# A change to a kernel

A Trainium2 kernel in Tile. Each change is traced through the code before it is run; then its result is given, and at the end why.

## The inputs

From the reference program:

~~~python
D_MODEL = 1024
BATCH = 1
SEQ = 1024
DEPTH = 1
DEC_BATCH = 8
DEC_SEQ = 1
PAST_LEN = 2048
PAGE_SIZE = 128
MIX_WIDTH = 2 * D_MODEL
SSD_WIDTH = MIX_WIDTH // 2
SSD_HEAD_DIM = 64
SSD_HEADS = SSD_WIDTH // SSD_HEAD_DIM
SSD_GROUPS = 4
SSD_HEADS_PER_GROUP = SSD_HEADS // SSD_GROUPS
SSD_STATE = 128
SSD_CHUNK = 128
CONV_W = 4
CONV_DIM = SSD_WIDTH + 2 * SSD_GROUPS * SSD_STATE
ATT_WIDTH = MIX_WIDTH // 4
ATT_HEAD_DIM = 64
ATT_HEADS = ATT_WIDTH // ATT_HEAD_DIM
DILATED_PAIRS = ((128, 1), (512, 4), (2048, 16))
MAX_WINDOW = 2048
ATT_BLOCK = 128
ROPE_THETA = 500000.0
ROPE_DIM = ATT_HEAD_DIM // 4
MEM_LEN = 256
CROSS_WIDTH = MIX_WIDTH // 4
CROSS_HEADS = 4
CROSS_HEAD_DIM = CROSS_WIDTH // CROSS_HEADS
NORM_EPS = 1e-6
N_IN = 2 * SSD_WIDTH + 2 * SSD_GROUPS * SSD_STATE + SSD_HEADS + 4 * ATT_WIDTH + 2 * CROSS_WIDTH
kernel_name = 'hymba_ssd_dilated_swa_memxattn_step'
F32 = jnp.float32
~~~

The reference program's inputs, by name, type and shape:

~~~text
x_prompt: float32 [1, 1024, 1024]
x_sample: float32 [8, 1, 1024]
mem_prompt: float32 [1, 256, 1024]
cache_win_k: float32 [1, 8, 2048, 8, 64]
cache_win_v: float32 [1, 8, 2048, 8, 64]
cache_mem_k: float32 [1, 8, 256, 4, 128]
cache_mem_v: float32 [1, 8, 256, 4, 128]
state_conv: float32 [1, 8, 3, 2048]
state_ssm: float32 [1, 8, 16, 64, 128]
pos_sample: int32 [8, 1]
ln_g: float32 [1, 1024]
w_in: float32 [1, 1024, 6160]
conv_w: float32 [1, 4, 2048]
conv_b: float32 [1, 2048]
dt_bias: float32 [1, 16]
a_log: float32 [1, 16]
d_skip: float32 [1, 16]
ssd_norm_g: float32 [1, 1024]
mem_norm_g: float32 [1, 1024]
w_mem_kv: float32 [1, 1024, 1024]
w_out: float32 [1, 2048, 1024]
final_norm_g: float32 [1024]
~~~

## The kernel

This version passes the check below. Parts that the changes do not touch are left out, as marked.

~~~python
import math
from collections import deque
from contextlib import ExitStack
import numpy as np
import concourse.bass as bass
import concourse.tile as tile
from concourse import mybir
from concourse._compat import with_exitstack
F32 = mybir.dt.float32
F32R = mybir.dt.float32r
I32 = mybir.dt.int32
AF = mybir.ActivationFunctionType
ALU = mybir.AluOpType
AX = mybir.AxisListType
PSUM = bass.MemoryType.PSUM
DRAM = bass.MemoryType.DRAM
P = 128
D = 1024
S = 1024
NB = 8
NT = S // P
KT = D // P
TOK = S + NB
CH = TOK // 3
EPS = 1e-6
BIG = 1.0e30
HUGE = 3.0e38
C_Z, C_X, C_B, C_C, C_DT = 0, 1024, 2048, 2560, 3072
C_Q, C_K, C_V, C_GA, C_QC, C_GC = 3088, 3600, 4112, 4624, 5136, 5648
@with_exitstack
def hybrid_step(ctx: ExitStack, tc: tile.TileContext, i, o, dbg=None):
    nc = tc.nc
    PE, ACT, DVE, POOL, SP = nc.tensor, nc.scalar, nc.vector, nc.gpsimd, nc.sync
    const = ctx.enter_context(tc.tile_pool(name="const", bufs=1))
    dram = ctx.enter_context(tc.tile_pool(name="dram", bufs=1, space=DRAM))
    phase = {}
    def psum_phase(name, **bufs):
        if phase:
            phase["guard"].__exit__(None, None, None)
        phase["guard"] = tc.tile_pool(name="psum" + name, bufs=1, space=PSUM, reuse_waits="tile")
        phase["pool"], phase["bufs"] = phase["guard"].__enter__(), bufs
    def bank(tag, name):
        return phase["pool"].tile([P, 512], F32, tag=tag, name=name, bufs=phase["bufs"][tag])
    psum_phase("A", acc=4, tp=2, o=2)
    def load(name, shape, dt=F32, src=None, pool=const):
        t = pool.tile(shape, dt, tag=name, name=name)
        SP.dma_start(t, i[name] if src is None else src)
        return t
    def as32(ap):
        return ap.bitcast(F32)
    def split(h, l, src, hi=ACT, lo=POOL, mid=None):
        if hi is ACT:
            ACT.copy(h, src)
        else:
            hi.tensor_copy(h, src)
        lo.tensor_tensor(l, src, as32(h), op=ALU.subtract)
    ident = load("ident", [P, P])
    identr = const.tile([P, P], F32R, tag="identr", name="identr")
    ACT.copy(identr, ident)
    nhalf = const.tile([P, 1], F32, tag="nhalf", name="nhalf")
    POOL.memset(nhalf, -0.5)
    def rstd(out, ss, n, scale, eps):
        POOL.tensor_scalar(out, ss, scale, eps, op0=ALU.mult, op1=ALU.add)
        POOL.tensor_tensor(out, out, nhalf[:n], op=ALU.pow)
    guards = {}
    def open_pool(name, side="left"):
        guards[name] = tc.tile_pool(name=name, bufs=1, side=side, reuse_waits="tile")
        return guards[name].__enter__()
    def close_pool(*names):
        for name in names:
            guards.pop(name).__exit__(None, None, None)
# ... lines 72 to 74 left out
    def add(name, prepare, work):
        fill.append([name, prepare, work, None])
    def spend(ns):
        now[0] += ns
        for b in list(background):
            if now[0] >= b[0]:
                wait = next(b[1], None)
                if wait is None:
                    background.remove(b)
                else:
                    b[0] = now[0] + wait
# ... lines 86 to 99 left out
    def until(name):
        while name not in finished:
            if not step():
                assert name in finished, name
    def drain():
        while step():
            pass
    def drive(main, ratio):
        owed = 0.0
        for ns in main:
            owed += -ns if ns < 0 else ns * ratio
            if ns > 0:
                spend(ns)
            while owed > 0:
                ns = step()
                if not ns:
                    owed = 0.0
                owed -= ns
    def later(ns, work):
        background.append([now[0] + ns, work])
    def settle():
        while background:
            b = min(background)
            now[0] = max(now[0], b[0])
            spend(0)
    small = ctx.enter_context(tc.tile_pool(name="small", bufs=1))
    sm_ = lambda shape, tag: small.tile(shape, F32, tag=tag, name=tag)
# ... lines 127 to 129 left out
    cat_d = dram.tile([2, NT, P, 8, P], F32, tag="cat_d", name="cat_d")
    z_d = dram.tile([8, P, S], F32, tag="z_d", name="z_d")
    hp_ = open_pool("hpool", "right")
    hTh = hp_.tile([P, KT, TOK], F32R, tag="hTh", name="hTh")
    hTl = hp_.tile([P, KT, TOK], F32R, tag="hTl", name="hTl")
# ... lines 135 to 139 left out
    def wpiece(name, src, n, dst=None):
        raw = wp_.tile([P, 2, 512], F32, tag="raw", name="raw_" + name, bufs=3)
        for ap, off in src:
            SP.dma_start(raw[:, :, off:off + ap.shape[1]], ap.rearrange("(k p) n -> p k n", p=P))
        h = wp_.tile([P, 2, 512], F32R, tag="wh", name="wh_" + name, bufs=6)
        l = wp_.tile([P, 2, 512], F32R, tag="wl", name="wl_" + name, bufs=6)
        split(h[:, :, :n], l[:, :, :n], raw[:, :, :n], lo=DVE)
        return h, l
    def wslot(name, cols, w=None):
        w = i["w_in"] if w is None else w
        out = []
        for j in range(4):
            off, src = 0, []
            for c0, n in cols:
                src.append((w[256 * j:256 * j + 256, c0:c0 + n], off))
                off += n
            out.append(wpiece(f"{name}{j}", src, off))
        return out
    def tok_major(ps, slot, xh, xl, n=512):
        for kt in range(KT):
            wh, wl = (t[:, kt % 2, :n] for t in slot[kt // 2])
            a, b = xh(kt), xl(kt)
            PE.matmul(ps, lhsT=a, rhs=wh, start=(kt == 0), stop=False)
            PE.matmul(ps, lhsT=a, rhs=wl, start=False, stop=False)
            PE.matmul(ps, lhsT=b, rhs=wh, start=False, stop=(kt == KT - 1))
    def fslot(name, c0, n=P, w=None):
        raw = w2_.tile([P, KT, P], F32, tag="fraw", name="raw_" + name, bufs=2)[:, :, :n]
        SP.dma_start(raw, (i["w_in"] if w is None else w)[:, c0:c0 + n].rearrange("(k p) n -> p k n", p=P))
        h = w2_.tile([P, KT, P], F32R, tag="fwh", name="wh_" + name, bufs=2)[:, :, :n]
        l = w2_.tile([P, KT, P], F32R, tag="fwl", name="wl_" + name, bufs=2)[:, :, :n]
        split(h, l, raw)
        return h, l
    q_d = dram.tile([S, 512], F32, tag="q_d", name="q_d")
    def gain(name, pool):
        t = pool.tile([P, D], F32, tag="gain", name=name)
        SP.dma_start(t, i[name].unsqueeze(0).to_broadcast([P, D]))
        return t
    def norm_T(pool, name, src, n, g, dh, dl):
        x = pool.tile([P, D], F32, tag="x", name="x_" + name, bufs=2)[:n]
        SP.dma_start(x, src)
        xs = pool.tile([P, D], F32, tag="xs", name="xs_" + name, bufs=2)[:n]
        ss = pool.tile([P, 1], F32, tag="ss", name="ss_" + name, bufs=2)[:n]
        ACT.activation(xs, x, AF.Square, accum_out=ss)
        rs = pool.tile([P, 1], F32, tag="rs", name="rs_" + name, bufs=2)[:n]
# ... lines 184 to 193 left out
    def rope(out, x, n, c, s, eng):
        t = xp_.tile([P, 4, 8, 8], F32, tag="ropet", name="ropet", bufs=2)[:n]
        cb, sb = (v.unsqueeze(1).to_broadcast([n, 8, 8]) for v in (c, s))
        x1, x2 = x[:, :, 0:8], x[:, :, 8:16]
        eng.tensor_tensor(t[:, 0], x1, cb, op=ALU.mult)
        eng.tensor_tensor(t[:, 1], x2, sb, op=ALU.mult)
        eng.tensor_tensor(t[:, 2], x2, cb, op=ALU.mult)
        eng.tensor_tensor(t[:, 3], x1, sb, op=ALU.mult)
        eng.tensor_tensor(out[:, :, 0:8], t[:, 0], t[:, 1], op=ALU.subtract)
        eng.tensor_tensor(out[:, :, 8:16], t[:, 2], t[:, 3], op=ALU.add)
    pos = load("pos_sample", [NB, 1], I32, pool=xc_)
    inv = load("inv", [NB, 8], src=i["inv"].unsqueeze(0).to_broadcast([NB, 8]), pool=xc_)
    posf = xc_.tile([NB, 1], F32, tag="posf", name="posf")
    DVE.tensor_copy(posf, pos)
    ang = xc_.tile([NB, 8], F32, tag="ang", name="ang")
    DVE.tensor_scalar(ang, inv, posf, None, op0=ALU.mult)
    turn = xc_.tile([NB, 8], F32, tag="turn", name="turn")
    turni = xc_.tile([NB, 8], I32, tag="turni", name="turni")
# ... lines 212 to 214 left out
    red = xc_.tile([NB, 8], F32, tag="red", name="red")
# ... lines 216 to 220 left out
    for sign in (1.0, -1.0):
        over = xc_.tile([NB, 8], F32, tag=f"over{sign}", name="over")
# ... lines 223 to 225 left out
    sin_s = xc_.tile([NB, 8], F32, tag="sin_s", name="sin_s")
    cos_s = xc_.tile([NB, 8], F32, tag="cos_s", name="cos_s")
    halfpi = xc_.tile([NB, 1], F32, tag="halfpi", name="halfpi")
    POOL.memset(halfpi, math.pi / 2)
    ACT.activation(sin_s, red, AF.Sin)
    neg = xc_.tile([NB, 8], F32, tag="neg", name="neg")
# ... lines 232 to 234 left out
    def norm_chunk(T):
        cs = slice(T * P, T * P + P) if T < NT else slice(S, TOK)
        src = i["x_prompt"][cs] if T < NT else i["x_sample"]
        norm_T(xp_, f"{T}", src, cs.stop - cs.start, ln_g, hTh[:, :, cs], hTl[:, :, cs])
    norm_chunk(0)
    qs_d = dram.tile([NB, 512], F32, tag="qs_d", name="qs_d")
    for name, c0, out, row in (("q", C_Q, q_d, qs_d), ("k", C_K, o["win_k"], o["win_k_s"]), ("v", C_V, o["win_v"], o["win_v_s"])):
        slot = wslot(name, [(c0, 512)])
        for T in range(NT + 1):
            if name == "q" and T < NT:
                norm_chunk(T + 1)
            n = P if T < NT else NB
            cs = slice(T * P, T * P + n)
            ps = bank("acc", f"{name}{T}")[:n]
            tok_major(ps, slot, lambda kt: hTh[:, kt, cs], lambda kt: hTl[:, kt, cs])
            t = xp_.tile([P, 512], F32, tag="qkv", name=f"{name}sb{T}", bufs=2)[:n]
            DVE.tensor_copy(t, ps)
            if name != "v":
                c, s = (cos[:, T], sin[:, T]) if T < NT else (cos_s, sin_s)
                v = t.rearrange("p (h d) -> p h d", h=8)
                rope(v, v, n, c, s, POOL)
            SP.dma_start(out[cs] if T < NT else row, t)
    def memory_kv():
        mth = xp_.tile([P, KT, 256], F32R, tag="mth", name="mth")
        mtl = xp_.tile([P, KT, 256], F32R, tag="mtl", name="mtl")
        mem_g = gain("mem_norm_g", xp_)
        for m in range(2):
            ms = slice(m * P, (m + 1) * P)
            norm_T(xp_, f"m{m}", i["mem_prompt"][ms], P, mem_g, mth[:, :, ms], mtl[:, :, ms])
        for f in range(8):
            wh, wl = fslot(f"m{f}", P * f, w=i["w_mem_kv"])
            ps = bank("acc", f"mem{f}")[:, :256]
            for kt in range(KT):
                PE.matmul(ps, lhsT=wh[:, kt], rhs=mth[:, kt], start=(kt == 0), stop=False)
                PE.matmul(ps, lhsT=wl[:, kt], rhs=mth[:, kt], start=False, stop=False)
                PE.matmul(ps, lhsT=wh[:, kt], rhs=mtl[:, kt], start=False, stop=(kt == KT - 1))
            t = xp_.tile([P, 256], F32, tag="mkv", name=f"mkv{f}", bufs=2)
            DVE.tensor_copy(t, ps)
            SP.dma_start(o["mem_k" if f < 4 else "mem_v"][:, f % 4], t)
    memory_kv()
    close_pool("xpool", "xcpool", "wpool")
    def feature_tile(name, c0, done, m=P):
        def work(wh, wl):
            for c in range(3):
                ps = bank("acc", f"{name}_{c}")[:m, :CH]
                cs = slice(c * CH, (c + 1) * CH)
                for kt in range(KT):
                    PE.matmul(ps, lhsT=wh[:, kt], rhs=hTh[:, kt, cs], start=(kt == 0), stop=False)
                    PE.matmul(ps, lhsT=wl[:, kt], rhs=hTh[:, kt, cs], start=False, stop=False)
                    PE.matmul(ps, lhsT=wh[:, kt], rhs=hTl[:, kt, cs], start=False, stop=(kt == KT - 1))
                    if kt == KT - 1:
                        done(ps, c, cs)
                    yield 437.0
        add(name, lambda: fslot(name, c0, m), lambda slot: work(*slot))
    def gate(acc_of, kt, gs, name):
        def done(ps, c, cs):
            t = gp_.tile([P, CH], F32, tag="gt", name=f"gt_{name}{c}", bufs=2)
            g = gp_.tile([P, CH], F32, tag="gg", name=f"gg_{name}{c}", bufs=2)
            ACT.activation(t, ps, AF.Tanh, scale=0.5)
            DVE.scalar_tensor_tensor(g, t, 1.0, ps, op0=ALU.add, op1=ALU.mult)
            n = min(cs.stop, S) - cs.start
            acc = acc_of()
            v = acc[:, cs.start:cs.start + n]
            DVE.scalar_tensor_tensor(v, v, 0.5, g[:, :n], op0=ALU.mult, op1=ALU.mult)
            if n < CH:
                POOL.tensor_scalar(gs, g[:, n:], 0.5, None, op0=ALU.mult)
                SP.dma_start(cat_d[0, :, :, kt].rearrange("t p n -> p t n"), acc.rearrange("p (t n) -> p t n", n=P))
        return done
    def z_tile(f):
        zs_ = []
        def done(ps, c, cs):
            if c == 0:
                zs_.append(gp_.tile([P, S], F32, tag="z", name=f"z{f}"))
            z = zs_[0]
            t = gp_.tile([P, CH], F32, tag="gt", name=f"tz{f}{c}", bufs=2)
            ACT.activation(t, ps, AF.Tanh, scale=0.5)
            n = min(cs.stop, S) - cs.start
            DVE.scalar_tensor_tensor(z[:, cs.start:cs.start + n], t[:, :n], 1.0, ps[:, :n], op0=ALU.add, op1=ALU.mult)
            if n < CH:
                DVE.scalar_tensor_tensor(zs[:, f], t[:, n:], 1.0, ps[:, n:], op0=ALU.add, op1=ALU.mult)
                SP.dma_start(z_d[f], z)
        feature_tile(f"z{f}", C_Z + P * f, done)
    def sample_attention(b_, name, H, sets, q_rows, rows_k, rows_v, scale, new, out):
        hd, R = 512 // H, NB * H
        t_ = lambda shape, tag, bufs=1: b_.tile(shape, F32, tag=tag, name=tag + name, bufs=bufs)
        sc = t_([P, sets, NB, H], "sc")
        for b in range(NB):
            qb = t_([P, 512], "qb")
            SP.dma_start(qb, q_rows[b:b + 1].to_broadcast([P, 512]))
            for s_ in range(sets):
                kt, pr = t_([P, 512], "kt", 3), t_([P, 512], "pr", 2)
                SP.dma_start(kt, rows_k(b, s_))
                POOL.tensor_tensor(pr, kt, qb, op=ALU.mult)
                DVE.tensor_reduce(sc[:, s_, b], pr.rearrange("p (h d) -> p h d", h=H), axis=AX.X, op=ALU.add)
        yield 1300.0 * sets * NB + 4000
        W = sets * P + (NB if new else 0)
        st = t_([R, W], "st")
        for s_ in range(sets):
            tp = bank("tp", f"sT{name}{s_}")
            PE.transpose(tp[:R, :P], sc[:, s_].rearrange("p b h -> p (b h)"), ident)
            DVE.tensor_copy(st[:, s_ * P:(s_ + 1) * P], tp[:R, :P])
        if new:
# ... lines 337 to 362 left out
        tp = bank("tp", f"sP{name}")
# ... lines 364 to 371 left out
        om = [t_([P, 512], "pr", 2) for _ in range(2)]
        order = [(g, s_, c) for g in range(2) for s_ in range(sets) for c in range(4)]
        tiles = {}
        def load_v(n):
            if n < len(order):
                g, s_, c = order[n]
                tiles[n] = t_([P, 512], "kt", 3)
                SP.dma_start(tiles[n], rows_v(4 * g + c, s_))
        for n in range(3):
            load_v(n)
        yield 3000.0
        for n, (g, s_, c) in enumerate(order):
            b, rr = 4 * g + c, slice(32 * c, 32 * c + H)
            if s_ == 0 and c == 0:
                POOL.memset(om[g], 0.0)
                ob = bank("o", f"so{name}{g}")
            PE.matmul(ob[rr], lhsT=pt[:, s_, b * H:(b + 1) * H], rhs=tiles.pop(n), start=(s_ == 0),
                      stop=(s_ == sets - 1 and not new), skip_group_check=True)
            load_v(n + 3)
            if s_ == sets - 1:
                if new:
                    PE.matmul(ob[rr], lhsT=pt[:NB, sets, b * H:(b + 1) * H], rhs=vn, start=False, stop=True, skip_group_check=True)
                DVE.tensor_tensor(om[g][rr], ob[rr], hm[rr], op=ALU.mult)
            yield 1200.0
        yield 2000.0
        fo = bank("tp", f"sfo{name}")
        for g in range(2):
            for f in range(4):
                PE.matmul(fo[:, (f * 2 + g) * 4:(f * 2 + g) * 4 + 4], lhsT=om[g][:, f * P:(f + 1) * P], rhs=sb4, start=True, stop=True, skip_group_check=True)
        DVE.tensor_copy(out, fo[:, :32].rearrange("p (f b) -> p f b", b=NB))
    psum_phase("B", acc=2, sc=2, tp=2, o=2)
    wk, wv, ck, cv = (i["cache_" + n] for n in ("win_k", "win_v", "mem_k", "mem_v"))
    dil = (1, 4, 16)
    win = lambda a: lambda b, s_: a[b, 2048 - 128 * dil[s_]:2048:dil[s_]]
    ca_ = [open_pool("cacc"), open_pool("cacc01")]
    sa_ = open_pool("saw")
    later(0, sample_attention(sa_, "w", 8, 3, qs_d, win(wk), win(wv), 0.125, (o["win_k_s"], o["win_v_s"], 3.0), oAs))
    cp_ = open_pool("cpool")
    CS = 128 ** -0.5
    mkh = cp_.tile([P, 4, 256], F32R, tag="mkh", name="mkh")
    mkl = cp_.tile([P, 4, 256], F32R, tag="mkl", name="mkl")
    mvs = cp_.tile([P, 2, 4, P], F32, tag="mvs", name="mvs")
    q_c, cacc = {}, {}
    def q_tile(c):
        def done(ps, n, cs):
            if n == 0:
                q_c[c] = [cp_.tile([P, S], F32R, tag=t, name=f"{t}{c}", bufs=2) for t in ("qch", "qcl")]
            qh, ql = q_c[c]
            e = min(cs.stop, S) - cs.start
            split(qh[:, cs.start:cs.start + e], ql[:, cs.start:cs.start + e], ps[:, :e], lo=DVE)
            if e < CH:
                DVE.tensor_copy(qcs[:, c], ps[:, e:])
        feature_tile(f"qc{c}", C_QC + P * c, done)
    def cross_attention():
        units = [(c, b, t) for c in range(4) for b in range(2) for t in range(2)]
        ps, pts, N = {}, {}, len(units)
        for n in range(N + 3):
            if n < N:
                c, b, t = units[n]
                until(f"qc{c}")
                qh, ql = q_c[c]
                sc = bank("sc", f"csc{n}")
                mx = cp_.tile([P, 3, 2], F32, tag="cmx", name=f"cmx{n}", bufs=4)
                p = ps[n] = cp_.tile([P, 2, 256], F32, tag="cp", name=f"cp{n}", bufs=4)
                for k in range(2):
                    T = 4 * b + 2 * t + k
                    v, cs = sc[:, 256 * k:256 * k + 256], slice(T * P, (T + 1) * P)
                    PE.matmul(v, lhsT=qh[:, cs], rhs=mkh[:, c], start=True, stop=False)
                    PE.matmul(v, lhsT=ql[:, cs], rhs=mkh[:, c], start=False, stop=False)
                    PE.matmul(v, lhsT=qh[:, cs], rhs=mkl[:, c], start=False, stop=True)
                DVE.tensor_reduce(mx[:, 0], sc.rearrange("p (k n) -> p k n", k=2), axis=AX.X, op=ALU.max)
                DVE.tensor_scalar(mx[:, 1], mx[:, 0], -CS, None, op0=ALU.mult)
                for k in range(2):
                    ACT.activation(p[:, k], sc[:, 256 * k:256 * k + 256], AF.Exp, scale=CS, bias=mx[:, 1, k:k + 1], accum_out=mx[:, 2, k:k + 1])
                DVE.reciprocal(mx[:, 2], mx[:, 2])
                for k in range(2):
                    DVE.tensor_scalar(p[:, k], p[:, k], mx[:, 2, k:k + 1], None, op0=ALU.mult)
                yield 640.0
            if 2 <= n < N + 2:
                c, b, t = units[n - 2]
                if t == 0:
                    pts[c, b] = cp_.tile([P, 2, 512], F32, tag="cpt", name=f"cpt{c}{b}", bufs=2)
                tp = bank("tp", f"cpT{n}").rearrange("p (m q) -> p m q", m=2)
                p = ps.pop(n - 2)
                for k in range(2):
                    for m in range(2):
                        PE.transpose(tp[:, m, k * P:(k + 1) * P], p[:, k, m * P:(m + 1) * P], ident)
                ACT.copy(pts[c, b][:, :, 256 * t:256 * t + 256], tp)
                yield 436.0
            if n >= 3 and units[n - 3][2] == 1:
# ... lines 462 to 466 left out
                if b == 0:
                    cacc[c] = ca_[c < 2].tile([P, S], F32, tag="cacc", name=f"cacc{c}", bufs=2)
                ACT.copy(cacc[c][:, 512 * b:512 * b + 512], ob)
                if b == 1:
                    finished.add(f"cross{c}")
                yield 1716.0
    def sample_cross(b_):
        qc_d = dram.tile([NB, 512], F32, tag="qc_d", name="qc_d")
        tp = bank("tp", "qcT")
        for c in range(4):
            PE.transpose(tp[:NB, c * P:(c + 1) * P], qcs[:, c], ident)
        qcr = b_.tile([NB, 512], F32, tag="qcr", name="qcr")
        DVE.tensor_copy(qcr, tp[:NB])
        SP.dma_start(qc_d, qcr)
        mem = lambda a: lambda b, s_: a[b, s_ * P:(s_ + 1) * P]
        yield from sample_attention(b_, "m", 4, 2, qc_d, mem(ck), mem(cv), CS, None, oXs)
    for c in range(4):
        q_tile(c)
    sam_ = open_pool("sam")
    for f in range(8):
        t = cp_.tile([P, 256], F32, tag="mkr", name=f"mkr{f}", bufs=2)
        SP.dma_start(t, o["mem_k" if f < 4 else "mem_v"][:, f % 4])
        if f < 4:
            split(mkh[:, f], mkl[:, f], t)
        else:
            if f == 4:
                until("qc0")
            tp = bank("tp", f"mvT{f}")
            for m in range(2):
                PE.transpose(tp[:, m * P:(m + 1) * P], t[:, m * P:(m + 1) * P], ident)
            ACT.copy(mvs[:, :, f - 4], tp[:, :256].rearrange("p (m d) -> p m d", m=2))
    gates = lambda c: feature_tile(f"gc{c}", C_GC + P * c, gate(lambda: cacc[c], 4 + c, gsX[:, c], f"x{c}"))
    for c in range(2):
        gates(c)
    def b1_main():
        started = False
        for ns in cross_attention():
            yield ns
            if not started and "qc3" in finished:
                started = True
                later(0, sample_cross(sam_))
    drive(b1_main(), 1.3)
    drain()
    settle()
    close_pool("sam", "cpool", "saw", "cacc01")
    psum_phase("B2", acc=2, sc=3, tp=2, o=1)
    ap_ = open_pool("apool")
    mask1, mask3 = load("mask1", [P, 256], pool=ap_), load("mask3", [P, P], pool=ap_)
    ml_d = dram.tile([4, 96, P], F32, tag="ml_d", name="ml_d")
    w_d = dram.tile([4, 3, 2, S], F32, tag="w_d", name="w_d")
    aacc = {}
    def window_attention(hp):
        hs = slice(hp * P, (hp + 1) * P)
        big = lambda tag, dt=F32, bufs=1: ap_.tile([P, S], dt, tag=tag, name=f"{tag}_{hp}", bufs=bufs)
        q2, kk = [big(f"q2{h}", F32R) for h in range(2)], [big(f"kk{h}", F32R) for h in range(2)]
        kl = big("kl", F32R)
        win_k, win_v = o["win_k"][:, hs], o["win_v"][:, hs]
        for c in range(2):
            rows = slice(512 * c, 512 * c + 512)
            qt = ap_.tile([P, 4, 2, 64], F32, tag="qt", name=f"qt_{hp}{c}")
            kt = ap_.tile([P, 4, 2, 64], F32, tag="kt", name=f"kt_{hp}{c}")
            SP.dma_start(qt, q_d[rows, hs].rearrange("(c p) (h d) -> p c h d", p=P, h=2))
            SP.dma_start(kt, win_k[rows].rearrange("(c p) (h d) -> p c h d", p=P, h=2))
            qs4 = ap_.tile([P, 4, 4, 64], F32R, tag="qs4", name=f"qs4_{hp}{c}")
            ks4 = ap_.tile([P, 4, 2, 2, 64], F32R, tag="ks4", name=f"ks4_{hp}{c}")
            kls = ap_.tile([P, 4, 2, 64], F32R, tag="kls", name=f"kls_{hp}{c}")
            ACT.copy(qs4[:, :, 0:4:3], qt)
            DVE.tensor_tensor(qs4[:, :, 1:3], qt, as32(qs4[:, :, 0:4:3]), op=ALU.subtract)
            ACT.copy(ks4.rearrange("p c h t d -> p (c h) t d"),
                     kt.rearrange("p c h d -> p (c h) d").unsqueeze(2).to_broadcast([P, 8, 2, 64]))
            POOL.tensor_tensor(kls, kt, as32(ks4[:, :, :, 0]), op=ALU.subtract)
            yield -3000.0
            qv, kv, lv = (t.rearrange(s) for t, s in ((qs4, "p c b d -> p c (b d)"), (ks4, "p c h t d -> p c h (t d)"), (kls, "p c h d -> p c (h d)")))
            for dst, src in ((q2[0], lambda b: qv[:, b, 0:P]), (kk[0], lambda b: kv[:, b, 0]), (kl, lambda b: lv[:, b]),
                             (q2[1], lambda b: qv[:, b, P:2 * P]), (kk[1], lambda b: kv[:, b, 1])):
                tp = bank("tp", f"qkT_{hp}{c}")
                for b in range(4):
                    PE.transpose(tp[:, b * P:(b + 1) * P].bitcast(F32R), src(b), identr)
                ACT.copy(dst[:, rows], tp)
                yield 250.0
        v1, v2, v3 = (ap_.tile([P, 8, P], F32, tag=f"v{n}", name=f"v{n}_{hp}") for n in range(3))
        SP.dma_start(v1, win_v.rearrange("(b p) d -> p b d", p=P))
        for b in range(2):
            SP.dma_start(v2[:, 4 * b:4 * b + 4], win_v[512 * b:512 * b + 512].rearrange("(p r) d -> p r d", r=4))
        SP.dma_start(v3, win_v.rearrange("(p r) d -> p r d", r=8))
        ml = ap_.tile([P, 2, 2, 3, 8], F32, tag="ml", name=f"ml_{hp}")
        acc = [big("acc1", bufs=2), big("acc2"), big("acc3")]
        aacc[hp] = acc[0]
        units = []
        for T in range(8):
            units.append((0, T, slice(128 * T, 128 * T + 128), slice(128 * max(T - 1, 0), 128 * T + 128),
                          [(v1, t) for t in range(max(T - 1, 0), T + 1)]))
        for b in range(2):
            for r in range(4):
                units.append((1, r * 2 + b, slice(512 * b + r, 512 * b + 512, 4), slice(r, 512 * b + 512, 4),
                              [(v2, 4 * t + r) for t in range(b + 1)]))
        for r in range(8):
            units.append((2, r, slice(r, S, 8), slice(r, S, 8), [(v3, r)]))
        halves = [slice(64 * h, 64 * h + 64) for h in range(2)]
        ps, pts, ob, N = {}, {}, None, len(units)
        for n in range(N + 4):
            if n < N:
                pair, u, qsl, ksl, vts = units[n]
                w = len(vts) * P
                sc = bank("sc", f"sc_{hp}{n}").rearrange("p (h k) -> p h k", h=2)
                mask = mask3 if pair == 2 else mask1[:, 256 - w:]
                for h in range(2):
                    PE.matmul(sc[:, h, :w], lhsT=q2[h][:, qsl], rhs=kk[h][:, ksl], start=True, stop=False)
                    PE.matmul(sc[:, h, :w], lhsT=q2[h][halves[h], qsl], rhs=kl[halves[h], ksl], start=False, stop=True)
                    sm = ap_.tile([P, 256], F32, tag="sm", name=f"sm_{hp}{n}{h}", bufs=6)[:, :w]
                    mx, den = ml[:, 0, h, pair, u:u + 1], ml[:, 1, h, pair, u:u + 1]
                    DVE.tensor_tensor_reduce(out=sm, in0=sc[:, h, :w], in1=mask, scale=-0.125, scalar=HUGE,
                                             op0=ALU.add, op1=ALU.min, accum_out=mx)
                    p = ps[n, h] = ap_.tile([P, 256], F32, tag="p", name=f"p_{hp}{n}{h}", bufs=6)
                    ACT.activation(p[:, :w], sm, AF.Exp, scale=-1.0, bias=mx, accum_out=den)
                yield 430.0
            if 2 <= n < N + 2:
                k = len(units[n - 2][4])
                tp = bank("tp", f"pT_{hp}{n}").rearrange("p (h k) -> p h k", h=2)
                pt = pts[n - 2] = ap_.tile([P, 2, 256], F32, tag="pt", name=f"pt_{hp}{n}", bufs=3)
                for h in range(2):
                    p = ps.pop((n - 2, h))
                    for t in range(k):
                        PE.transpose(tp[:, h, t * P:(t + 1) * P], p[:, t * P:(t + 1) * P], ident)
                DVE.tensor_copy(pt[:, :, :k * P], tp[:, :, :k * P])
                yield 218.0 * k
            if n >= 4:
                m = n - 4
# ... lines 595 to 597 left out
                for t, (v, b) in enumerate(vts):
                    for h in range(2):
                        PE.matmul(ob[halves[h], m % 4], lhsT=v[:, b, halves[h]], rhs=pt[:, h, t * P:(t + 1) * P],
                                  start=(t == 0), stop=(t == len(vts) - 1), skip_group_check=True)
                if m % 4 == 3:
                    g = m // 4 % 2
                    if pair == 0:
                        dst = acc[0][:, 512 * g:512 * g + 512].rearrange("p (b q) -> p b q", b=4)
                    elif pair == 1:
                        dst = acc[1][:, 512 * g:512 * g + 512].rearrange("p (q r) -> p r q", r=4)
                    else:
                        dst = acc[2].rearrange("p (q r) -> p r q", r=8)[:, 4 * g:4 * g + 4]
                    ACT.copy(dst, ob)
                yield 268.0 * len(vts)
        tp = bank("tp", f"mlT_{hp}")
        PE.transpose(tp[:96, :P], ml.rearrange("p a h r u -> p (a h r u)"), ident)
        mlT = ap_.tile([96, P], F32, tag="mlT", name=f"mlT_{hp}", bufs=1)
        DVE.tensor_copy(mlT, tp[:96, :P])
        SP.dma_start(ml_d[hp], mlT)
        rb = ap_.tile([16, 2, 3, P], F32, tag="rb", name=f"rb_{hp}", bufs=1)
        for a in range(2):
            src = ml_d[hp, a * 48:(a + 1) * 48].rearrange("(h r u) n -> r h (u n)", h=2, r=3)
            SP.dma_start(rb[:, a, 0], src[0].rearrange("h (t n) -> h t n", t=8))
            for h in range(2):
                SP.dma_start(rb[8 * h:8 * h + 8, a, 1], src[1, h].rearrange("(r t m) -> t r m", r=4, t=8))
                SP.dma_start(rb[8 * h:8 * h + 8, a, 2], src[2, h].rearrange("(r t m) -> t r m", r=8, t=8))
        nat = ap_.tile([16, 2, 3, P], F32, tag="nat", name=f"nat_{hp}", bufs=1)
        POOL.tensor_copy(nat[:, :, 0], rb[:, :, 0])
# ... lines 626 to 628 left out
        mm = ap_.tile([16, P], F32, tag="mm", name=f"mm_{hp}", bufs=1)
        wt = ap_.tile([16, 3, P], F32, tag="wt", name=f"wt_{hp}", bufs=1)
        DVE.tensor_tensor(mm, nat[:, 0, 0], nat[:, 0, 1], op=ALU.min)
        DVE.tensor_tensor(mm, mm, nat[:, 0, 2], op=ALU.min)
        bc = lambda t: t.unsqueeze(1).to_broadcast([16, 3, P])
        DVE.tensor_tensor(wt, bc(mm), nat[:, 0], op=ALU.subtract)
        ACT.activation(wt, wt, AF.Exp)
        DVE.tensor_tensor(nat[:, 1], wt, nat[:, 1], op=ALU.mult)
        DVE.tensor_tensor(mm, nat[:, 1, 0], nat[:, 1, 1], op=ALU.add)
        DVE.tensor_tensor(mm, mm, nat[:, 1, 2], op=ALU.add)
        DVE.reciprocal(mm, mm)
        DVE.tensor_tensor(wt, wt, bc(mm), op=ALU.mult)
        SP.dma_start(w_d[hp].rearrange("r h (t n) -> (h t) r n", t=8), wt)
        for r in range(3):
            wb = ap_.tile([P, S], F32, tag="wb", name=f"wb_{hp}{r}")
            SP.dma_start(wb, w_d[hp, r].unsqueeze(1).to_broadcast([2, 64, S]))
            (DVE if r == 0 else POOL).tensor_tensor(acc[r], acc[r], wb, op=ALU.mult)
        DVE.tensor_tensor(acc[0], acc[0], acc[1], op=ALU.add)
        DVE.tensor_tensor(acc[0], acc[0], acc[2], op=ALU.add)
        finished.add(f"att{hp}")
    for c in range(2, 4):
        gates(c)
    order = (("z0", "z1"), ("z2", "ga0", "z3"), ("z4", "ga1", "z5"), ("z6", "ga2", "z7"))
    for hp in range(4):
        for name in order[hp]:
            n = int(name[-1])
            if name[0] == "z":
                z_tile(n)
            else:
                feature_tile(name, C_GA + P * n, gate(lambda n=n: aacc[n], n, gsA[:, n], f"a{n}"))
        drive(window_attention(hp), 1.4)
    feature_tile("ga3", C_GA + P * 3, gate(lambda: aacc[3], 3, gsA[:, 3], "a3"))
    drain()
    DVE.tensor_tensor(catAXs[:, :4], oAs, gsA, op=ALU.mult)
    DVE.tensor_tensor(catAXs[:, 4:], oXs, gsX, op=ALU.mult)
    close_pool("apool", "cacc", "gp")
    psum_phase("C", acc=2, sc=2, tp=2, o=2)
    cs2_ = ctx.enter_context(tc.tile_pool(name="catS2", bufs=1, reuse_waits="tile"))
    c2_ = lambda shape, tag: cs2_.tile(shape, F32, tag=tag, name=tag)
    xsr, dts, nega, dsk = c2_([P, 16, NB], "xsr"), c2_([NB, 16], "dts"), c2_([P, 16], "nega"), c2_([P, 8], "dsk")
    ng = load("ssd_norm_g", [P, 8], pool=cs2_)
    cw, cb = load("conv_w", [P, 16, 4], pool=cs2_), load("conv_b", [P, 16], pool=cs2_)
    tri = load("tri", [P, P], pool=cs2_)
    ones = c2_([P, P], "ones")
    sc_ = open_pool("scpool")
    dp_ = open_pool("dpool")
    one = lambda shape, tag, dt=F32: sc_.tile(shape, dt, tag=tag, name=tag)
    tmp = lambda shape, tag, dt=F32: dp_.tile(shape, dt, tag=tag, name=tag)
    for h in range(2):
        SP.dma_start(dsk[64 * h:64 * h + 64], i["d_skip"].rearrange("(t h) -> h t", h=2)[h].unsqueeze(0).to_broadcast([64, 8]))
    POOL.tensor_scalar(cw, cw, 0.5, None, op0=ALU.mult)
    POOL.tensor_scalar(cb, cb, 0.5, None, op0=ALU.mult)
    POOL.memset(ones, 1.0)
    sel = load("sel", [32, 16], pool=dp_)
    selr = one([32, 16], "selr", F32R)
    ACT.copy(selr, sel)
    dtb = tmp([P, 16], "dtb")
    SP.dma_start(dtb, i["dt_bias"].unsqueeze(0).to_broadcast([P, 16]))
# ... lines 687 to 689 left out
    dtT = tmp([16, TOK], "dtT")
    feature_tile("dt", C_DT, lambda ps, c, cs: DVE.tensor_copy(dtT[:, cs], ps), 16)
    drain()
    u = tmp([P, 9, 16], "dtu")
    tp = bank("tp", "dtt")
    for T in range(9):
        n = P if T < 8 else NB
        PE.transpose(tp[:n, 16 * T:16 * T + 16], dtT[:, T * P:T * P + n], ident[:16, :16])
    POOL.memset(u[:, 8], 0.0)
# ... lines 699 to 717 left out
    DVE.tensor_tensor(adt, dt[:, :8], nega.unsqueeze(1).to_broadcast([P, 8, 16]), op=ALU.mult)
    flat = lambda t: t.rearrange("p t h -> p (t h)")
    cs_p, tot_p = bank("sc", "cs_p"), bank("sc", "tot_p")
    PE.matmul(cs_p[:, :P], lhsT=tri, rhs=flat(adt), start=True, stop=True)
    PE.matmul(tot_p[:, :P], lhsT=ones, rhs=flat(adt), start=True, stop=True)
    acs = one([P, 8, 16], "acs")
    dtd = one([P, 8, 16], "dtd")
# ... lines 725 to 731 left out
    split(ac2[:, :, 0], ac2[:, :, 1], acs)
    rows = one([32, S], "rows", F32R)
    for b in range(2):
        tp = bank("tp", f"rows{b}")
        for T in range(4):
            PE.transpose(tp[:32, T * P:(T + 1) * P].bitcast(F32R), ac2[:, 4 * b + T].rearrange("p a h -> p (a h)"), identr)
        DVE.tensor_copy(rows[:, 512 * b:512 * b + 512], tp[:32])
    close_pool("dpool")
    sp_ = open_pool("spool")
    cvp = one([P, 16, 3], "cvp")
    ss_d = dram.tile([4, S], F32, tag="ss_d", name="ss_d")
    rs_d = dram.tile([4, S], F32, tag="rs_d", name="rs_d")
    def conv_tile(ft, pool, key):
        state = []
        def done(ps, c, cs):
            if c == 0:
                state.append(cv_.tile([P, 3 + TOK], F32, tag="xb", name=f"xb{ft}", bufs=2))
                POOL.memset(state[0][:, 0:3], 0.0)
            xb = state[0]
            ACT.copy(xb[:, 3 + cs.start:3 + cs.stop], ps)
            if c < 2:
                return
            POOL.tensor_copy(cvp[:, ft], xb[:, S:S + 3])
            POOL.tensor_copy(xsr[:, ft], xb[:, 3 + S:])
            xc = xconv[key] = pool.tile([P, S], F32, tag=key[0], name=f"xc{ft}")
# ... lines 757 to 759 left out
            for b in range(2):
                half = slice(512 * b, 512 * b + 512)
                t = cv_.tile([P, 512], F32, tag="tanh", name=f"th{ft}{b}")
                ACT.activation(t, xc[:, half], AF.Tanh)
# ... lines 764 to 766 left out
    def conv_group(g):
        pool = (cv_, cvB_)[g % 2]
        for key, ft in (("xB", 8 + g), ("x0", 2 * g), ("xC", 12 + g), ("x1", 2 * g + 1)):
            conv_tile(ft, pool, (key, g))
    def ssd_group(g):
# ... lines 772 to 774 left out
        for f in (2 * g, 2 * g + 1):
            zt[f] = sp_.tile([P, S], F32, tag="zt", name=f"zt{f}", bufs=3)
            SP.dma_start(zt[f], z_d[f])
        hs = slice(4 * g, 4 * g + 4)
        bc64 = lambda t, n=4: t.unsqueeze(2).to_broadcast([P, n, 64])
        cols = lambda T: slice(T * P, (T + 1) * P)
        halves = [slice(512 * b, 512 * b + 512) for b in range(2)]
        xds, xes, bts, sts, cbms, ms, cxs, st = {}, {}, {}, {}, {}, {}, {}, None
        for k in range(12):
            if k < 8:
# ... lines 785 to 789 left out
                xds[T] = sp_.tile([P, 4, 64], F32, tag="xdt", name=f"xdt{g}{T}", bufs=8)
                DVE.tensor_tensor(xds[T], x4, bc64(dt[:, T, hs]), op=ALU.mult)
                xes[T] = sp_.tile([P, 4, 64], F32, tag="xdd", name=f"xdd{g}{T}", bufs=2)
                DVE.tensor_tensor(xes[T], x4, bc64(dtd[:, T, hs]), op=ALU.mult)
                bts[T] = sp_.tile([P, P], F32, tag="bt", name=f"bt{g}{T}", bufs=2)
                ACT.copy(bts[T], tp[:, 256:384])
                yield 327.0
            if k in (1, 5):
                b = k // 4
                cbp = bank("sc", f"cb{g}{b}")
                for T in range(4):
                    c = cols(4 * b + T)
                    PE.matmul(cbp[:, cols(T)], lhsT=Bt[:, c], rhs=Ct[:, c], start=True, stop=True)
                cbms[b] = sp_.tile([P, 4, P], F32, tag="cbm", name=f"cbm{g}{b}", bufs=2)
                DVE.tensor_tensor(cbms[b], cbp.rearrange("p (t l) -> p t l", t=4), tri.unsqueeze(1).to_broadcast([P, 4, P]), op=ALU.mult)
                yield 872.0
            if 2 <= k < 10:
                u = k - 2
                b, h = u // 4, u % 4
                ab = bank("sc", f"ab{g}{u}")
                PE.matmul(ab, lhsT=selr[:, 4 * g + h:4 * g + h + 1].to_broadcast([32, P]), rhs=rows[:, halves[b]], start=True, stop=True)
                m = ms[u] = sp_.tile([P, 4, P], F32, tag="m", name=f"m{g}{u}", bufs=3)
                for T in range(4):
# ... lines 813 to 815 left out
                cx = cxs[u] = sp_.tile([P, 512], F32, tag="cx", name=f"cx{g}{u}", bufs=3)
                ACT.activation(cx, ab, AF.Exp)
                POOL.tensor_tensor(cx, cx, Ct[:, halves[b]], op=ALU.mult)
                yield 213.0
            if 1 <= k < 9:
                T = k - 1
                sts[T] = st
                sn = bank("tp", f"sn{g}{T}")[:, :256]
                PE.matmul(sn, lhsT=bts.pop(T), rhs=xes.pop(T).rearrange("p h d -> p (h d)"), start=True, stop=True)
                new = sp_.tile([P, 4, 64], F32, tag="st", name=f"st{g}{T}", bufs=8)
                sn4 = sn.rearrange("p (h d) -> p h d", h=4)
                if st is None:
                    DVE.tensor_copy(new, sn4)
                else:
                    stc = sp_.tile([P, 4, 64], F32, tag="stc", name=f"stc{g}{T}")
# ... lines 831 to 834 left out
            if k >= 4:
# ... lines 836 to 838 left out
                if j == 0:
                    yb = bank("o", f"y{g}{u}")
                m, cx, o_ = ms.pop(u), cxs.pop(u), slice(64 * j, 64 * j + 64)
                for n in range(4):
                    T = 4 * b + n
                    off = sts[T] is not None
                    PE.matmul(yb[o_, cols(n)], lhsT=xds[T][:, h], rhs=m[:, n], start=True, stop=not off, skip_group_check=True)
                    if off:
                        PE.matmul(yb[o_, cols(n)], lhsT=sts[T][:, h], rhs=cx[:, cols(n)], start=False, stop=True, skip_group_check=True)
                if j == 1:
                    f = 2 * g + jp
                    yt = sp_.tile([P, 512], F32, tag="yt", name=f"yt{g}{u}")
                    DVE.scalar_tensor_tensor(yt, xt[jp][:, halves[b]], dsk[:, f:f + 1], yb, op0=ALU.mult, op1=ALU.add)
                    POOL.tensor_tensor(zt[f][:, halves[b]], zt[f][:, halves[b]], yt, op=ALU.mult)
                yield 1000.0
        tp = bank("tp", f"fin{g}")
        for k in range(2):
            PE.transpose(tp[:, cols(k)], st[:, 2 * k:2 * k + 2].rearrange("p h d -> p (h d)"), ident)
        so = sp_.tile([P, 256], F32, tag="so", name=f"so{g}", bufs=1)
        ACT.copy(so, tp[:, :256])
        SP.dma_start(o["ssm"][256 * g:256 * g + 256].rearrange("(k p) n -> p k n", p=P), so.rearrange("p (k n) -> p k n", k=2))
        sqs = {}
        for b in range(2):
            for f in range(2):
                sqs[b, f] = sp_.tile([P, 512], F32, tag="sq", name=f"sq{g}{b}{f}", bufs=4)
# ... lines 864 to 866 left out
        for b in range(2):
            for f in range(2):
                for k in range(2):
                    r = 64 * b + 32 * k
                    PE.matmul(nb[r:r + 1, :256], lhsT=ones[:, 0:1], rhs=sqs[b, f][:, 256 * k:256 * k + 256], start=(f == 0), stop=(f == 1), skip_group_check=True)
        yield 1000.0
        sr = sp_.tile([P, 256], F32, tag="sr", name=f"sr{g}", bufs=1)
        for r in range(0, P, 32):
            ACT.copy(sr[r:r + 1], nb[r:r + 1, :256])
        SP.dma_start(ss_d[g].rearrange("(a n) -> a n", a=4), sr[0:P:32])
        rs = sp_.tile([P, 8], F32, tag="rs", name=f"rs{g}", bufs=1)
        SP.dma_start(rs, ss_d[g].rearrange("(p n) -> p n", n=8))
        POOL.tensor_scalar(rs, rs, 1.0 / 256, 4 * EPS, op0=ALU.mult, op1=ALU.add)
        POOL.tensor_tensor(rs, rs, nhalf.to_broadcast([P, 8]), op=ALU.pow)
        SP.dma_start(rs_d[g].rearrange("(p n) -> p n", n=8), rs)
        for b in range(2):
            half = slice(512 * b, 512 * b + 512)
            rb = sp_.tile([P, 512], F32, tag="rsb", name=f"rsb{g}{b}", bufs=1)
            SP.dma_start(rb, rs_d[g, half].unsqueeze(0).to_broadcast([P, 512]))
# ... lines 886 to 893 left out
    for g in range(3):
        conv_group(g + 1)
        drive(ssd_group(g), 1.9)
        drain()
    SP.dma_start(o["conv"], cvp)
# ... lines 899 to 902 left out
    yo = [op1.tile([P, D], F32, tag=f"yo{T}", name=f"yo{T}") for T in range(N1)]
    pieces = {}
    def out_piece(stage, half, q):
        r0 = 1024 * (1 - stage) + 256 * q
        raw = ow.tile([P, 2, 512], F32, tag="oraw", name=f"oraw{stage}{half}{q}", bufs=2)
        SP.dma_start(raw, i["w_out"][r0:r0 + 256, 512 * half:512 * half + 512].rearrange("(k p) n -> p k n", p=P))
        wh = ow.tile([P, 2, 512], F32R, tag="owh", name=f"owh{stage}{half}{q}", bufs=8)
        wl = ow.tile([P, 2, 512], F32R, tag="owl", name=f"owl{stage}{half}{q}", bufs=8)
        split(wh, wl, raw)
        pieces[half, q] = wh, wl
    def out_chunk(stage, T, fin=None):
        n = P if T < NT else NB
        cs = slice(T * P, T * P + n)
        def prepare():
            xh = ow.tile([P, 8, P], F32R, tag="oxh", name=f"oxh{stage}{T}", bufs=2)[:, :, :n]
            xl = ow.tile([P, 8, P], F32R, tag="oxl", name=f"oxl{stage}{T}", bufs=2)[:, :, :n]
            if stage == 0:
                SP.dma_start(yo[T][:n], i["x_prompt"][cs] if T < NT else i["x_sample"])
            if T < NT:
                ct = ow.tile([P, 8, P], F32, tag="oct", name=f"oct{stage}{T}", bufs=2)
                SP.dma_start(ct, cat_d[stage, T])
            else:
                ct = catSs if stage else catAXs
            split(xh, xl, ct, lo=DVE)
            return xh, xl
        def work(xh, xl):
            y = yo[T][:n]
            for half in range(2):
                ps = bank("acc", f"op{stage}{T}{half}")[:n]
                for kt in range(8):
                    wh, wl = (t[:, kt % 2] for t in pieces[half, kt // 2])
                    PE.matmul(ps, lhsT=xh[:, kt], rhs=wh, start=(kt == 0), stop=False)
                    PE.matmul(ps, lhsT=xh[:, kt], rhs=wl, start=False, stop=False)
                    PE.matmul(ps, lhsT=xl[:, kt], rhs=wh, start=False, stop=(kt == 7))
                    if kt == 7:
                        hs = slice(512 * half, 512 * half + 512)
                        DVE.tensor_tensor(y[:, hs], y[:, hs], ps, op=ALU.add)
                    yield 640.0
            if stage == 1:
                ss = fin.tile([P, 2], F32, tag="oss", name=f"oss{T}", bufs=2)[:n]
                for half in range(2):
                    sq = fin.tile([P, 512], F32, tag="osq", name=f"osq{T}{half}", bufs=2)[:n]
# ... lines 945 to 947 left out
                DVE.scalar_tensor_tensor(y, y, ss[:, 0:1], fg[:n], op0=ALU.mult, op1=ALU.mult)
                SP.dma_start(o["y"][cs] if T < NT else o["y_s"], y)
        add(f"out{stage}{T}", prepare, lambda x: work(*x))
    for half in range(2):
        for q in range(4):
            out_piece(0, half, q)
    for T in range(N1):
        out_chunk(0, T)
    drive(ssd_group(3), 1.9)
    close_pool("convB", "spool", "scpool")
    def sample_ssm(b_):
        t_ = lambda shape, tag, bufs=1: b_.tile(shape, F32, tag=tag, name=tag, bufs=bufs)
# ... lines 960 to 964 left out
        u, t = t_([P, 16, NB], "svu"), t_([P, 16, NB], "svt")
        bc = lambda ap: ap.to_broadcast([P, 16, NB])
        DVE.tensor_tensor(u, xsr, bc(cw[:, :, 3:4]), op=ALU.mult)
        DVE.tensor_tensor(u, u, bc(cb.unsqueeze(2)), op=ALU.add)
# ... lines 969 to 973 left out
        xs_d = dram.tile([NB, 2048], F32, tag="xs_d", name="xs_d")
        dt_d = dram.tile([NB, 16], F32, tag="dt_d", name="dt_d")
        y_d = dram.tile([NB, 1024], F32, tag="y_d", name="y_d")
# ... lines 977 to 1017 left out
        tp = bank("tp", "ysT")
# ... lines 1019 to 1031 left out
        POOL.tensor_tensor(rs, rs, nhalf.unsqueeze(2).to_broadcast([P, 4, NB]), op=ALU.pow)
# ... lines 1033 to 1037 left out
    yo += [op2.tile([P, D], F32, tag=f"yo{T}", name=f"yo{T}") for T in range(N1, NT + 1)]
# ... lines 1039 to 1055 left out
IN_SHAPES = ["x_prompt", "x_sample", "mem_prompt", "cache_win_k", "cache_win_v", "cache_mem_k", "cache_mem_v",
             "state_conv", "state_ssm", "pos_sample", "ln_g", "w_in", "conv_w", "conv_b", "dt_bias", "a_log",
             "d_skip", "ssd_norm_g", "mem_norm_g", "w_mem_kv", "w_out", "final_norm_g"]
OUTS = {
# ... lines 1060 to 1063 left out
def feature_tiles(a):
    a = a.reshape(a.shape[:-1] + (a.shape[-1] // P, P))
    return np.ascontiguousarray(np.moveaxis(a, (-1, -2), (0, 1)))
def arrays_in(inp):
# ... lines 1068 to 1088 left out
    row = np.arange(P) % 32
# ... lines 1090 to 1094 left out
    out["sel"] = np.tile(np.eye(16, dtype=np.float32), (2, 1))
    return {n: np.ascontiguousarray(v) for n, v in out.items()}
def kernel(**inputs):
# ... lines 1098 to 1101 left out
    i = {n: nc.dram_tensor(n, a.shape, mybir.dt.from_np(a.dtype), kind="ExternalInput").ap() for n, a in arrays.items()}
    o = {n: nc.dram_tensor("o_" + n, s, F32, kind="ExternalOutput").ap() for n, s in OUTS.items()}
# ... lines 1104 to 1119 left out
~~~

## The check

Each version is built for the chip and then run in the instruction-level simulator with its race detector on. The run must end, and the outputs must be finite and agree with the reference within bounds. A version can fail by a data race, a semaphore race, a deadlock, NaN or inf, wrong values, a read of memory that it has not written, or a refusal by the build. The simulator fills memory that was never written with NaN and refuses most reads of bytes that still belong to an earlier tile. Tile gives a tile its slot at its first write; tiles of one tag take their slots in the order in which the code first writes them, while other ready work may be reordered; a deadlock over slots is found when the kernel is built. The race detector takes semaphore waits and drains, with what follows from them, as order. Queue order serves between TensorE's matmuls and transposes, except in the row-tile case below; on another engine it does not order a compute instruction's write after an earlier compute instruction's read, whatever the distance. It also counts as data races, when nothing orders them, two engines on one PSUM bank and 32-partition quadrant, reads included; two matmuls from different row tiles of one tiling mode into one bank and quadrant; and two Pool instructions in which different Q7 cores both read or both write the same 16 partitions, the cores being counted from each operand's start partition. A wait on an engine's compute instruction covers its earlier compute instructions. Most reads of SBUF or PSUM bytes last written under another tensor's name are refused, padding included.

## Change 1, to the kernel above

~~~diff
--- before.py
+++ after.py
@@ -573,6 +573,7 @@
                 for h in range(2):
                     PE.matmul(sc[:, h, :w], lhsT=q2[h][:, qsl], rhs=kk[h][:, ksl], start=True, stop=False)
                     PE.matmul(sc[:, h, :w], lhsT=q2[h][halves[h], qsl], rhs=kl[halves[h], ksl], start=False, stop=True)
+                for h in range(2):
                     sm = ap_.tile([P, 256], F32, tag="sm", name=f"sm_{hp}{n}{h}", bufs=6)[:, :w]
                     mx, den = ml[:, 0, h, pair, u:u + 1], ml[:, 1, h, pair, u:u + 1]
                     DVE.tensor_tensor_reduce(out=sm, in0=sc[:, h, :w], in1=mask, scale=-0.125, scalar=HUGE,
@@ -648,7 +649,7 @@
         finished.add(f"att{hp}")
     for c in range(2, 4):
         gates(c)
-    order = (("z0", "z1"), ("z2", "ga0", "z3"), ("z4", "ga1", "z5"), ("z6", "ga2", "z7"))
+    order = (("z0",), ("z1", "z2", "ga0"), ("z3", "z4", "ga1"), ("z5", "z6", "ga2", "z7"))
     for hp in range(4):
         for name in order[hp]:
             n = int(name[-1])
@@ -656,7 +657,7 @@
                 z_tile(n)
             else:
                 feature_tile(name, C_GA + P * n, gate(lambda n=n: aacc[n], n, gsA[:, n], f"a{n}"))
-        drive(window_attention(hp), 1.4)
+        drive(window_attention(hp), 1.1)
     feature_tile("ga3", C_GA + P * 3, gate(lambda: aacc[3], 3, gsA[:, 3], "a3"))
     drain()
     DVE.tensor_tensor(catAXs[:, :4], oAs, gsA, op=ALU.mult)
~~~

### Trace

1. The diff, hunk by hunk.
- Hunk 1: a second `for h in range(2):` splits the head loop in `window_attention`. All four matmuls into the PSUM tile `sc` (tag "sc", 3 banks in phase B2) are now written before the two reduce/Exp pairs. It touches `sm`, `p` (6 slots each) and `ml`.
- Hunk 2: `order` moves z1, z3 and z5 one head pair later, and ga0, ga1 and ga2 from second to third place in their groups.
- Hunk 3: the `drive` ratio falls from 1.4 to 1.1, so fewer filler steps are traced per yield.

2. Hunk 1, accumulation bits. `sc` is one bank, with head 0 in columns 0..255 and head 1 in 256..511. The PE order is h0 `start=True`, h0 `stop=True`, h1 `start=True`, h1 `stop=True`. The Trainium skill, page "PSUM — Partial Sum Buffer", states that a first matmul clears the written-bits of its bank and quadrants but not the data, and that matmuls complete in program order. Does h1's start spoil h0? The h0 group has both its matmuls behind it and receives no more, so its sums stay and VectorE reads them intact.

3. Hunk 1, neighbours on PE. The h0 closing matmul reads partitions 0..63 (`halves[0]`) and h1's reads 64..127, which are different row tiles writing one bank. Previously the VectorE read of h0 was traced between the two heads, so h1's matmuls were ordered behind a wait. That wait is now gone. The PE stream for unit n is:
- A0: K=128, columns 0..w
- B0: rows 0..63
- A1: K=128, columns 256..256+w
- B1: rows 64..127

B0 and B1 are both 64-row matmuls of one tiling mode, from different row tiles, into the same bank and all four quadrants (M=128). The skill page warns that different row tiles must not access one bank together and leaves their synchronisation to software. Is anything between B0 and B1? Only A1, a full-row matmul, with no semaphore. The check accepts queue order on TensorE except across row tiles, and counts exactly this pair as a race.

4. Could order pass through A1? B0 to A1 and A1 to B1 are each a change of tiling mode. A1 occupies all 128 rows, overlapping both row tiles. If the detector chains queue order from B0 to A1 to B1, the pair is ordered; if it compares B0 and B1 directly, it is not. The check's wording extends "what follows from them" to waits and drains. In the old code the chain was B0, wait, reduce h0, wait, A1, B1, a real semaphore path. In the new code both reduces follow B1, and nothing waits on B0 before B1 issues. The Trainium skill does not say that an intervening full-row matmul separates two row tiles. This is met at hp=0, n=0, with w=128: columns 0..127 against 256..383 of one bank.

5. Hunk 1, SBUF slots. `sm` and `p` are still allocated h0 then h1, two per unit. The `p` tiles of unit n are released by the transposes at trip n+2, so units n, n+1 and n+2 hold 6 slots, equal to `bufs=6`. The allocation order is the same and no slot cycle arises.

6. Hunks 2 and 3, gate timing. `ga{n}` reads `aacc[n]`, complete once `window_attention(n)` has run. It is added in group n+1, after that drive returns, so it is never early. Can it be late? `acc1` has 2 slots: the tile of hp=n+2 takes the slot of hp=n, first written at trip 7 (m=3), so ga{n} should be traced before that. Each tile costs 24 × 437 = 10488 ns. The positive yields per head pair:
- transposes: 10 × 250 = 2500
- scores: 24 × 430 = 10320
- key blocks: 15 + 12 + 8 = 35, times (218 + 268) = 17010

The total is 29830; times 1.1 is 32813, plus 6000 from the two negative yields, giving 38813 ns, or 3.7 tiles. The body of `step` is left out; the count takes one yield per step, first in first out.

7. Queue per group. hp=0 holds gc2, gc3 and z0: 3 tiles, within 3.7. hp=1 holds z1, z2 and ga0: 3. hp=2 holds z3, z4 and ga1: 3. hp=3 holds 4 tiles, with ga2 third. The tail of z7 is finished by `drain()` along with ga3. Every gate but ga3 is therefore traced inside its own group, and the `acc1` slots free in time. All z0..z7 remain present, once each.

8. Weighing. The filler reorder and ratio close on the count of 3 tiles against 3.7, and the written-bits close on the group order. The open item is step 3: two 64-row matmuls from different row tiles into the `sc` bank lose the VectorE wait that lay between them, on every schedule, from the first unit. The doubt is whether the full-row matmul between them counts as order. The forecast is a data race on the PSUM bank.

Verdict before the run: it fails with a data race (chance of passing: 42 in 100).

### Result

The version failed with a data race.

~~~text
PsumBankConflict: PSUM bank conflict (core 0): PE WRITE(sc_00_3342) and the earlier PE WRITE(sc_00_3342) both use PSUM bank 4, partitions 0-31, and nothing orders them: the earlier instruction is PE instruction #1729 and engine PE is only synchronized with PE instructions through #1713. PSUM collision: two Tensor Engine matmuls from different row tiles (stationary operands at SBUF partitions 0 and 64, tiling mode 64x128) write the same PSUM bank quadrant (partitions 0-127 and 0-127) without ordering. The PE array runs different row tiles of one tiling mode concurrently; on trn2 this is NRT error 1004 (PSUM_COLLISION) at 4 or more fp32 columns per matmul and silently wrong sums at 1-2 columns.
Prior Instruction I-3344 :  PE Matmult out=[dt.float32@sc_00_3342_set:[[512, 128], [1, 128]]] in=[dt.float32r@kl_0_3160_set:[[1024, 64], [1, 128]], dt.float32r@q20_0_3156_set:[[1024, 64], [1, 128]]] start_tensor_calc=False stop_tensor_calc=True tile_size=(64, 128) tile_position=(0, 0) 
Current Instruction I-3346 :  PE Matmult out=[dt.float32@sc_00_3342_set+256:[[512, 128], [1, 128]]] in=[dt.float32r@kl_0_3160_set+65536:[[1024, 64], [1, 128]], dt.float32r@q21_0_3157_set+65536:[[1024, 64], [1, 128]]] start_tensor_calc=False stop_tensor_calc=True tile_size=(64, 128) tile_position=(64, 0)  update:S[PE_49]+=7
~~~

## Trying a fix

Step 3 found this: I-3344 is B0 (`kl_0`, `q20_0`, row tile 0) and I-3346 is B1 (`q21_0`, row tile 64), both writing bank 4 through `sc_00`, with PE synchronized only through #1713. The repair separates their banks, keeping all four matmuls ahead of the reduces.

~~~diff
--- before.py
+++ after.py
@@ -569,13 +569,13 @@
                 pair, u, qsl, ksl, vts = units[n]
                 w = len(vts) * P
-                sc = bank("sc", f"sc_{hp}{n}").rearrange("p (h k) -> p h k", h=2)
+                sc = [bank("sc", f"sc_{hp}{n}{h}") for h in range(2)]
                 mask = mask3 if pair == 2 else mask1[:, 256 - w:]
                 for h in range(2):
-                    PE.matmul(sc[:, h, :w], lhsT=q2[h][:, qsl], rhs=kk[h][:, ksl], start=True, stop=False)
-                    PE.matmul(sc[:, h, :w], lhsT=q2[h][halves[h], qsl], rhs=kl[halves[h], ksl], start=False, stop=True)
+                    PE.matmul(sc[h][:, :w], lhsT=q2[h][:, qsl], rhs=kk[h][:, ksl], start=True, stop=False)
+                    PE.matmul(sc[h][:, :w], lhsT=q2[h][halves[h], qsl], rhs=kl[halves[h], ksl], start=False, stop=True)
                 for h in range(2):
                     sm = ap_.tile([P, 256], F32, tag="sm", name=f"sm_{hp}{n}{h}", bufs=6)[:, :w]
                     mx, den = ml[:, 0, h, pair, u:u + 1], ml[:, 1, h, pair, u:u + 1]
-                    DVE.tensor_tensor_reduce(out=sm, in0=sc[:, h, :w], in1=mask, scale=-0.125, scalar=HUGE,
+                    DVE.tensor_tensor_reduce(out=sm, in0=sc[h][:, :w], in1=mask, scale=-0.125, scalar=HUGE,
                                              op0=ALU.add, op1=ALU.min, accum_out=mx)
                     p = ps[n, h] = ap_.tile([P, 256], F32, tag="p", name=f"p_{hp}{n}{h}", bufs=6)
~~~

Each head's tile gets its own bank, and a bank's next tile waits for the reduce that followed both of its matmuls. Phase B2 stays at 2 + 3 + 2 + 1 = 8 banks. Two tiles per unit over 3 slots make unit n wait for reduces of units n-2 and n-1; their `p` slots need transposes no later than trip n-2, so no slot cycle appears. The left-out `step` body remains a small risk for the gates. Chance of passing: 88 in 100.

The patched version passed the check.

The pass confirms that separate banks remove the row-tile pair while all four matmuls are still written before the reduces; it was not run on a chip. The patch cures the fault. It gives up lookahead: with two tiles per unit over three slots, unit n's second bank waits for h0's reduce of unit n-1, where in change 1 without the patch the whole unit waited on unit n-3. The new `order` and the ratio 1.1 stay, but no run tested them alone.

## Why change 1 failed

The rule is in the message and in the Trainium skill, page "PSUM — Partial Sum Buffer": different row tiles of one tiling mode must not write one bank and quadrant unsynchronised. That page reports error 1004 at four or more fp32 columns, so the hazard is real on a chip; the case with a full-row matmul between the two was not run there. Before the change, h0's `DVE.tensor_tensor_reduce` on `sc` stood between the heads, and h1's matmuls waited for it.

The trace in hindsight. Step 3 decided it, by naming the two 64-row matmuls and the lost wait on h0's reduce; step 4 placed them rightly at the first unit. The result settles the doubt of steps 4 and 8: the detector does not chain queue order through the full-row matmul A1. Steps 6 and 7 rested on the left-out body of `step` (one yield per step, first in first out); their sums recount to 29830, 38813 and 10488. The trace named no second fault, and the patched version keeps the new `order` and the ratio 1.1.

To carry over. When PSUM readers are moved behind a run of matmuls into one bank, check whether two of those matmuls come from different row tiles of one tiling mode, write one quadrant, and had the wait on the moved reader as their only order. A full-row matmul between them does not count as order for the race detector.
